# A change to a kernel

A Trainium2 kernel in raw Bass. Each change is traced through the code before it is run; then its result is given, and at the end why.

## The inputs

From the reference program:

~~~python
D_MODEL = 1024
BATCH = 1
SEQ = 512
DEPTH = 1
DEC_BATCH = 8
DEC_SEQ = 1
PAST_LEN = 4096
PAGE_SIZE = 128
N_META = 16
MLA_HEADS = 8
Q_LORA = 384
KV_LORA = 256
NOPE_DIM = 64
ROPE_DIM = 32
V_DIM = 64
ROPE_THETA = 10000.0
Q_BLOCK = 128
RET_HEADS = 4
RET_DK = 128
RET_DV = 128
RET_CHUNK = 128
D_FF = 2816
CONV_W = 3
LN_EPS = 1e-5
RMS_EPS = 1e-6
ALPHA = (2 * DEPTH) ** 0.25
BETA = (8 * DEPTH) ** -0.25
IN_SIZES = (Q_LORA, KV_LORA, ROPE_DIM, RET_HEADS * RET_DK, RET_HEADS * RET_DK, RET_HEADS * RET_DV, RET_HEADS * RET_DV, D_MODEL, D_MODEL)
N_IN = Q_LORA + KV_LORA + ROPE_DIM + 2 * RET_HEADS * RET_DK + 2 * RET_HEADS * RET_DV + 2 * D_MODEL
kernel_name = 'mla_retention_convffn_hybrid_step'
~~~

The reference program's inputs, by name, type and shape:

~~~text
x_prompt: float32 [1, 512, 1024]
x_sample: float32 [8, 1, 1024]
cache_kv_latent: float32 [1, 320, 128, 256]
cache_k_rope: float32 [1, 320, 128, 32]
state_retention: float32 [1, 8, 4, 128, 128]
state_ffn_conv: float32 [1, 8, 2, 2816]
page_table: int32 [8, 32]
meta_tokens: float32 [16, 1024]
ln0_g: float32 [1024]
ln0_b: float32 [1024]
w_in: float32 [1, 1024, 4768]
q_norm_g: float32 [1, 384]
kv_norm_g: float32 [1, 256]
w_uq: float32 [1, 384, 8, 96]
w_uk: float32 [1, 256, 8, 64]
w_uv: float32 [1, 256, 8, 64]
ret_gn_g: float32 [1, 512]
w_attn_out: float32 [1, 512, 1024]
w_ret_out: float32 [1, 512, 1024]
w_o: float32 [1, 1024, 1024]
ln1_g: float32 [1, 1024]
ln1_b: float32 [1, 1024]
w_ffn_in: float32 [1, 1024, 5632]
conv_w: float32 [1, 3, 2816]
conv_b: float32 [1, 2816]
w_ffn_out: float32 [1, 2816, 1024]
ln2_g: float32 [1, 1024]
ln2_b: float32 [1, 1024]
~~~

## The kernel

This version passes the check below. Parts that the changes do not touch are left out, as marked.

~~~python
from contextlib import ExitStack, contextmanager
import numpy as np
import concourse.bass as bass
from concourse import mybir
ALU = mybir.AluOpType
ACT = mybir.ActivationFunctionType
F32 = mybir.dt.float32
F32R = mybir.dt.float32r
I32 = mybir.dt.int32
AX = mybir.AxisListType.X
P = 128
D = 1024
KT = D // P
SEQ, META, DEC = 512, 16, 8
COLS = DEC + META + SEQ
HALF = COLS // 2
T0 = DEC + META
# ... lines 18 to 23 left out
HEADS, NOPE, ROPE, VD = 8, 64, 32, 64
# ... lines 25 to 27 left out
DFF = 2816
FT = DFF // P
PAGE, NPAGES = 128, 32
PAST = PAGE * NPAGES
NCH = 8
# ... lines 33 to 39 left out
SLOT_W = 256
FFN_TILES = (12, 10)
def tile_cols(t):
    return (0, T0) if t == 0 else (T0 + P * (t - 1), P)
def live_tile(t):
    return (0, LT0) if t == 0 else (LT0 + P * (t - 1), P)
def shape_constants():
# ... lines 47 to 54 left out
    mc, ms = rope_rows(ROPE // 2)
# ... lines 56 to 94 left out
class Count:
    def __init__(self, sem, step=1, start=0):
        self.sem, self.step, self.n, self.term, self.inside = sem, step, start, 0, False
    def add(self, k=1):
        assert not k or not Count.looping or self.inside, f"not declared in the loop: {self.sem}"
        self.n += k
    def after(self, k=1):
        self.add(k)
        assert self.n > 0, f"a wait against zero: {self.sem}"
        return self.term + self.n * self.step
# ... lines 105 to 118 left out
        c.term, c.inside = 0, False
def build(nc, ins, outs):
    ctx = ExitStack()
    with ctx:
        consts = {k: nc.inline_tensor(v, name=k + "_const") for k, v in shape_constants().items()}
        sems = {}
        def sem(name):
            sems[name] = ctx.enter_context(nc.semaphore(name))
            return sems[name]
# ... lines 128 to 134 left out
        XH = fixed("x_hi", [P, KT, COLS], F32R)
        XL = fixed("x_lo", [P, KT, COLS], F32R)
        RAW = fixed("w_raw", [P, 2, 8, SLOT_W])
        WH = fixed("w_hi", [P, 2, 8, SLOT_W], F32R)
        WL = fixed("w_lo", [P, 2, 8, SLOT_W], F32R)
# ... lines 140 to 146 left out
        SQ = fixed("square_consts", [P, 5, P])
        SMALL = fixed("small_consts", [P, 94])
        VT = fixed("vectors_T", [P, 9])
        CV = fixed("conv_T", [P, 88])
        PV = fixed("conv_prev_T", [P, FT, 2 * DEC])
# ... lines 152 to 161 left out
        IDX = fixed("page_rows", [P, DEC, NCH + 1], I32)
        IDX2 = fixed("page_pair_rows", [P, DEC, NCH // 2], I32)
# ... lines 164 to 169 left out
            assert off % 32 == 0, name
            return nc.alloc_sbuf_tensor_at(name, shape, dt, offset=base + arena + off)
        def plan(start, *items):
            got, off = [], start
            for name, shape, *dt in items:
                got.append(at(name, off, shape, *dt))
                off += -(-int(np.prod(shape[1:])) * 4 // 32) * 32
            return got, off
# ... lines 178 to 184 stand in the diff
            ("rk", [P, COLS]), ("rv", [P, COLS]), ("rg", [P, COLS]), ("rot_swap", [P, COLS]),
            ("rot_tmp", [P, COLS]), ("rq_dec", [P, 4, P]), ("k_dec", [P, NT, P]), ("v_tok", [P, NT, P]),
            ("k_tok0", [P, P]), ("v_blocks", [P, DEC, P], F32R), ("inner", [P, 4, P]), ("inner0", [P, T0]),
            ("states", [P, NT, P]), ("state_s", [P, DEC, P]), ("o_T", [P, COLS]), ("o_cent", [P, COLS]),
            ("o_sq", [P, COLS]), ("o_rstd", [P, COLS]))
        (KS, VS, QBL, SOUT), _ = plan(
            101152, ("k_stack", [P, P], F32R), ("v_stack", [P, P], F32R), ("q_diag", [P, DEC, 32]), ("state_rows", [P, P]))
        (QN, CNT, MR, QSQ, RIN, TQ), e2 = plan(
            0, ("q_lat", [P, 3, COLS]), ("c_lat", [P, 2, COLS]), ("mla_rope", [P, COLS]), ("lat_sq", [P, 3, COLS]),
            ("lat_rms", [P, COLS]), ("rope_tmp", [P, 2, COLS]))
        assert e2 <= e0
        (CTOK, _, KTB, _, KRT, KRO, UQ, UK), e2 = plan(
            32768, ("c_tok", [P, NT, KVL]), ("gap0", [P, 944]), ("k_heads", [P, 2, COLS]), ("gap1", [P, 1200]),
            ("k_rope_T", [P, COLS]), ("k_rope_tok", [P, NT, ROPE]), ("w_uq", [P, 3, 2, P]), ("w_uk", [P, 2, P]))
        (QT, _, VB, UKT, SG, _), e2 = plan(
# ... lines 200 to 203 left out
        (PGC,), _ = plan(0, ("pages_c", [P, 2, NPAGES, KVL]))
        (_, CTX, QAB, UV), e3b = plan(e3, ("gap5", [P, 392]), ("c_tok0", [T0, KVL]), ("q_abs", [P, 2, DEC, HEADS]), ("w_uv", [P, 2, 512]))
# ... lines 206 to 211 left out
        (QRP,), _ = plan(102752, ("q_spread", [P, DEC, 9, HEADS]))
# ... lines 213 to 224 left out
        (BH, BL, _, GWR, GWA), e5 = plan(
            0, ("ret_hi", [P, 4, LCOLS], F32R), ("ret_lo", [P, 4, LCOLS], F32R), ("gap4", [P, 8 * DEAD]), ("gated_ret", [P, 2, 2, LCOLS]),
            ("gated", [P, 2, LCOLS]))
# ... lines 228 to 232 left out
        XS = at("x_sum_T", 84000, [P, KT, COLS])
# ... lines 234 to 240 left out
        (TH, TL, HX), _ = plan(e6, ("x_sums_hi", [P, 4, 4, LHALF], F32R), ("x_sums_lo", [P, 4, 4, LHALF], F32R),
                               ("w_sum_hi5", [P, 4, P], F32R))
# ... lines 243 to 246 left out
        PS = ctx.enter_context(nc.psum_tensor("PS", [P, 8, 512], F32))
# ... lines 248 to 255 left out
        def head_space(hh, lo, n, rows=P):
            return PS[0:rows, 4 + 2 * hh:6 + 2 * hh, :].rearrange("p a b -> p (a b)")[:, lo:lo + n]
        def score_width(t):
            return META + P * t if t else META
        xT_scr = nc.dram_tensor("x_T_scratch", (P, KT, COLS), F32, kind="Internal").ap()
        g_scr = nc.dram_tensor("gate_scratch", (2, KT, P, LCOLS), F32, kind="Internal").ap()
        s_free = [sem(f"psum_free{p}") for p in range(4)]
        s_fa = [sem(f"psum_full_for_act{p}") for p in range(4)]
        s_fd = [sem(f"psum_full_for_dve{p}") for p in range(4)]
        s_act, s_dve, s_pool = sem("act_own_order"), sem("dve_own_order"), sem("pool_own_order")
# ... lines 266 to 272 stand in the diff
                 "head_w_landed proj_done q_heads_ready uk_T_ready scores_full nmax_ready exp_ready "
                 "probs_ready probs_turned probs_back attn_done gate_full gate_stored0 gate_stored1 "
                 "kr_landed idx_in gate_free0 gate_free1 idx_ready rope_pages0 rope_pages1 rope_turned "
                 "page_turned q_spread half_scored q_staged parts_back "
# ... lines 277 to 293 stand in the diff
        w_in = ins["w_in"][0].rearrange("(k p) n -> p k n", p=P)
        w_ffi = ins["w_ffn_in"][0].rearrange("(k p) n -> p k n", p=P)
        w_ffo = ins["w_ffn_out"][0].rearrange("(k p) n -> p k n", p=P)
        w_ao = ins["w_attn_out"][0].rearrange("(k p) n -> p k n", p=P)
        w_ro = ins["w_ret_out"][0].rearrange("(k p) n -> p k n", p=P)
        w_o = ins["w_o"][0].rearrange("(k p) n -> p k n", p=P)
        w_uq = ins["w_uq"][0].rearrange("(k p) h n -> p k h n", p=P)
        w_uk = ins["w_uk"][0].rearrange("(k p) h n -> p k (h n)", p=P)
        w_uv = ins["w_uv"][0].rearrange("(k p) h n -> p k (h n)", p=P)
# ... lines 303 to 305 left out
        N_MERGE = N_GATE + 8
# ... lines 307 to 313 left out
        COL_A, COL_B = slice(0, T0 + 2 * P), slice(T0 + 2 * P, COLS)
# ... lines 315 to 338 left out
        def place(n, nk=8):
            if N_MERGE <= n < N_MERGE + 4 and nk == 4:
                k0 = 4 * ((n - N_MERGE) % 2)
                return buf(N_MERGE), slice(k0, k0 + 4)
            return buf(n), slice(0, nk)
        QUARTERS = quarter_homes()
# ... lines 345 to 360 left out
        def _(sp):
# ... lines 362 to 365 left out
            def slot(par, parts, first=False):
                if not first:
                    sp.wait_ge(raw_free.sem, raw_free.after())
                for dst, src in parts:
                    sp.dma_start(dst, src).then_inc(s_win[par], 16)
# ... lines 371 to 374 left out
            sp.dma_start(XK[0:DEC, 0, :], ins["x_sample"][:, 0, :]).then_inc(s_x[0], 16)
            sp.dma_start(XK[DEC:T0, 0, :], ins["meta_tokens"]).then_inc(s_x[0], 16)
            for t in range(1, 3):
                sp.dma_start(XK[:, t, :], ins["x_prompt"][0, P * (t - 1):P * t, :]).then_inc(s_x[t], 16)
            cols_slot(0, w_in, OFF_RK, OFF_RV, first=True)
            for t in range(3, NT):
                sp.dma_start(XK[:, t, :], ins["x_prompt"][0, P * (t - 1):P * t, :]).then_inc(s_x[t], 16)
            cols_slot(1, w_in, OFF_RQ, OFF_RG, first=True)
            c2 = S["consts2_landed"]
            sp.dma_start(RR[:], consts["ret_rope"].ap()).then_inc(c2, 16)
            sp.dma_start(HC[:], consts["ret_head"].ap()).then_inc(c2, 16)
            sp.dma_start(SMALL[:], consts["small"].ap()).then_inc(c2, 16)
            sp.dma_start(CN[:].rearrange("p a b -> p (a b)"),
                         ins["state_ffn_conv"][0].rearrange("b j f -> (b j) f")).then_inc(c2, 16)
# ... lines 389 to 405 left out
            sp.wait_ge(S["x_feat"], 2)
            sp.wait_ge(S["x_feat_dve"], 3)
            sp.dma_start(xT_scr, XS[:]).then_inc(S["x_tok_stored"], 16)
# ... lines 409 to 422 left out
            sp.dma_start(MR[64:P, :], consts["mla_rope"].ap()).then_inc(S["idx_in"], 16)
# ... lines 424 to 435 left out
            def store(dst, src):
                sp.dma_start(dst, src).then_inc(S["out_stored"], 16)
# ... lines 438 to 473 left out
            sp.wait_ge(s_done, N_MERGE + 6)
# ... lines 475 to 478 left out
            for j, name in enumerate(("ln1_g", "ln1_b")):
                sp.dma_start(GB1[:, j, :], ins[name][0].partition_broadcast(P)).then_inc(S["gb_landed"], 16)
# ... lines 481 to 485 left out
            for part, nf in enumerate(FFN_TILES):
# ... lines 487 to 496 left out
                else:
                    for j, (jj, s) in enumerate(Y_SLOTS):
                        cols_slot(no + j, w_ffo, jj * 2 * P, jj * 2 * P + P, hk, f0 + hk * s)
                        if j == 3:
                            sp.wait_ge(S["y_first"], 1)
# ... lines 502 to 521 left out
        def _(pool):
            chain = Count(S["pool_own_order"])
            turned = Count(S["ln_turned"])
# ... lines 525 to 546 left out
            for b in range(1, DEC):
                for c in range(0, NCH, 2):
                    if b >= 3:
                        pool.wait_ge(S["pv_chunk"], (b - 3) * NCH + c + 2)
                    pool.sem_inc(S["go_on"])
                    turned = (b - 1) * NCH + c
                    if turned > 0:
                        pool.wait_ge(S["page_turned"], turned)
# ... lines 555 to 560 left out
        def _(act):
            chain = Count(S["act_own_order"])
            landed = [Count(s_win[j], 16) for j in range(2)]
            reuse = Count(s_done)
            done = Count(s_done)
            fa = [Count(s_fa[p]) for p in range(4)]
            def hi(n, nk=8, first=False):
                par = buf(n)
                act.wait_ge(landed[par].sem, landed[par].after(2))
                if not first:
# ... lines 571 to 581 stand in the diff
                act.dma_start(VR[j * FT:(j + 1) * FT, 1, :],
                              ins["conv_w"][0, j].rearrange("(k p) -> k p", p=P)).then_inc(S["consts_landed"], 16)
            act.dma_start(VR[3 * FT:4 * FT, 1, :],
                          ins["conv_b"][0].rearrange("(k p) -> k p", p=P)).then_inc(S["consts_landed"], 16)
            stats, turned = Count(S["stats_ready"]), Count(S["ln_turned"])
            def deviation_of(t, tile=live_tile):
                r = tile(t)[1]
# ... lines 589 to 622 stand in the diff
                    ins_ = nc.scalar.activation(two(SW[lo:lo + 64, :]), pair(0, 64 - lo, 128 - lo), ACT.Copy,
                                                scale=scale)
                ins_.then_inc(S["swap_ready"], 1)
            def centred():
                act.wait_ge(fa[2].sem, fa[2].after())
                nc.scalar.activation(two(OC[:]), pair(2), ACT.Copy)
                nc.scalar.activation(two(OSQ[:]), pair(2), ACT.Square).then_inc(S["sq_ready"], 1)
            def deviation():
                act.wait_ge(fa[3].sem, fa[3].after())
                nc.scalar.activation(two(ORS[:]), pair(3), ACT.Sqrt, bias=EPS[:, 0:1]).then_inc(S["sd_ready"], 1)
            sample_rows = Count(S["sample_rows"])
            def sample_rows_back():
                act.wait_ge(sample_rows.sem, sample_rows.after())
                nc.scalar.activation(SOUT[:], PS[:, 6, 0:P], ACT.Copy).then_inc(S["rows_back"], 1)
            def ret_head(prev, n_next):
# ... lines 638 to 646 left out
                nc.scalar.activation(two(RV[:]), pair(1), ACT.Copy).then_inc(s_free[1], 1)
# ... lines 648 to 666 left out
            nc.scalar.activation(two(QN[:, 0, :]), pair(0), ACT.Copy).then_inc(s_free[0], 1)
            sample_rows_back()
            act.wait_ge(done.sem, done.after())
            nc.scalar.activation(two(QN[:, 1, :]), pair(1), ACT.Copy).then_inc(s_free[1], 1)
# ... lines 671 to 676 left out
            nc.scalar.activation(two(QN[:, 2, :]), pair(0), ACT.Copy).then_inc(s_free[0], 1)
# ... lines 678 to 686 left out
            nc.scalar.activation(two(CNT[:, 0, :]), pair(0), ACT.Copy).then_inc(s_free[0], 1)
            act.wait_ge(done.sem, done.after())
            nc.scalar.activation(two(CNT[:, 1, :]), pair(1), ACT.Copy).then_inc(chain.sem, 1)
# ... lines 690 to 702 left out
            def gate(g, p, full=False):
                s, m, half = g // 4, (g // 2) % 2, g % 2
# ... lines 705 to 718 left out
                ins_.then_inc(S[f"gate_free{half}"], 1)
# ... lines 720 to 807 left out
            def parts_back(a):
                act.wait_ge(scored.sem, scored.after())
                nc.scalar.activation(SPART[:, a, :], PS[:, 4 + a, 0:P], ACT.Copy).then_inc(S["parts_back"], 1)
            pv_full = Count(S["pv_full"])
            def outputs_back(b):
                act.wait_ge(pv_full.sem, pv_full.after())
                nc.scalar.activation(OPART[:], PS[:, pv_bank(b), :], ACT.Copy).then_inc(S["o_parts"], 1)
            def ret_hi():
                act.wait_ge(S["pv_chunk"], (DEC - 2) * NCH + 5)
                nc.scalar.activation(BH[:], BT[:, :, DEAD:], ACT.Copy).then_inc(S["ab_hi"], 1)
# ... lines 818 to 837 left out
            for k in (slice(0, 2), slice(2, 4)):
                nc.scalar.activation(AH[:, k], AT[:, k, DEAD:], ACT.Copy).then_inc(S["ab_hi"], 1)
            hi(N_MERGE + 3, 4)
            m_added = Count(S["m_added"])
            def merged_hi(jj):
                act.wait_ge(m_added.sem, m_added.after())
                nc.scalar.activation(MH[:, 2 * jj:2 * jj + 2, :], GWA[:], ACT.Copy, scale=0.5).then_inc(S["m_hi"], 1)
# ... lines 845 to 854 left out
            def row_hi(t):
                act.wait_ge(turned.sem, turned.after())
                cols, r = live_cols(t)
# ... lines 858 to 860 left out
                last.then_inc(S["x_hi_ready"], 1)
            def hi_behind(n, tiles):
                act.wait_ge(S["o_full"], tiles)
# ... lines 864 to 885 left out
            def conv_start(m, f):
# ... lines 887 to 891 left out
                nc.scalar.activation(AB[:, m, 2 + LHALF - DEC:], PS[:, 2 * m + 1, 0:LHALF], ACT.Copy).then_inc(chain.sem, 1)
# ... lines 893 to 895 left out
                nc.scalar.activation(css(f), PS[:, 2 * m, 0:DEC].rearrange("p (k r) -> p k r", k=2),
                                     ACT.Copy).then_inc(s_free[m], 1)
                act.wait_ge(chain.sem, chain.after(0))
                nc.scalar.activation(ACC[:, m, DEC:], AB[:, m, 0:LMETA + SEQ], ACT.Identity,
                                     scale=CV[:, bass.ds(f, 1)], bias=CV[:, bass.ds(f + 3 * FT, 1)])
# ... lines 901 to 903 left out
            for part, nf in enumerate(FFN_TILES):
# ... lines 905 to 909 left out
                def hidden_hi(i, m):
                    act.wait_ge(h_ready.sem, h_ready.after())
                    nc.scalar.activation(FH[:, bass.ds(i * 2 + m, 1), :].rearrange("p a c -> p (a c)"), GL[:, m],
                                         ACT.Copy).then_inc(S["h_hi"], 1)
# ... lines 914 to 929 left out
                def save(j, bank, products):
                    act.wait_ge(product.sem, product.after(products))
                    nc.scalar.activation(SV[:, j], PS[:, bank, 0:LHALF], ACT.Copy).then_inc(S["sum_saved"], 1)
                def next_quarters(n):
                    par = buf(n)
                    a11, a12, _, a22 = raw_quarters(par)
# ... lines 936 to 988 left out
            def hi_out(j):
                u = j // 2 - 1
                if j % 2 == 0:
                    act.wait_ge(S["y_first"], u + 1)
                else:
                    act.wait_ge(S["y_full"], 2 * u + 2 if u < 3 else 2 * u + 4)
# ... lines 995 to 1005 left out
        def _(dve):
# ... lines 1007 to 1023 left out
            std, x_hi = Count(S["std_ready"]), Count(S["x_hi_ready"])
# ... lines 1025 to 1027 left out
            def x_stats(t):
                r = tile_cols(t)[1]
                dve.wait_ge(s_x[t], 16 if t else 32)
                for j in range(2):
                    V.bn_stats(STAT[0:r, t, j, :], XK[0:r, t, 512 * j:512 * j + 512]).then_inc(chain.sem, 1)
                    chain.add()
                dve.wait_ge(chain.sem, chain.after(0))
                V.bn_aggr(MV[0:r, t, :], STAT[0:r, t, :, :].rearrange("p a b -> p (a b)")).then_inc(S["stats_ready"], 1)
                stats.add()
            def x_norm(t):
                r = tile_cols(t)[1]
                dve.wait_ge(std.sem, std.after())
                V.reciprocal(RSV[0:r, t:t + 1], SDV[0:r, t:t + 1]).then_inc(chain.sem, 1)
                dve.wait_ge(chain.sem, chain.after())
                V.tensor_scalar(XK[0:r, t, :], XK[0:r, t, :], MV[0:r, t, 0:1], RSV[0:r, t:t + 1], ALU.subtract, ALU.mult
# ... lines 1043 to 1084 stand in the diff
            final_stored = Count(S["final_state_stored"], 16)
            c2 = Count(S["consts2_landed"], 16)
            dve.wait_ge(c2.sem, c2.after(8))
            def rotate(dst, scale, s_out):
                dve.wait_ge(swap_ready.sem, swap_ready.after())
                V.tensor_tensor(TP[:], SW[:], RR[:, 1, :], ALU.mult)
                V.scalar_tensor_tensor(two(dst), pair(0), scale, two(RR[:, 0, :]), ALU.mult, ALU.mult).then_inc(chain.sem, 1)
                dve.wait_ge(chain.sem, chain.after())
                V.tensor_tensor(dst, dst, TP[:], ALU.add).then_inc(s_out, 1)
            def head_const(h, c0, n):
                return HC[:, bass.ds(h, 1), c0:c0 + n].rearrange("p a c -> p (a c)")
            C_KD, C_KD0, C_G1, C_GP = (2 * P + T0 + j for j in range(4))
            def outputs_back(h):
                dve.wait_ge(fd[3].sem, fd[3].after())
                V.tensor_copy(OT[:, DEC:T0], PS[:, 7, DEC:T0])
# ... lines 1100 to 1182 left out
            V.tensor_scalar(IDX[:, :, NCH], PTI[:], 4.0, SMALL[:, 24:25], ALU.mult, ALU.add).then_inc(S["idx_ready"], 1)
# ... lines 1184 to 1223 left out
            def tokens_back():
# ... lines 1225 to 1232 left out
                V.tensor_copy(KRO[0:T0, 0, :], PS[0:T0, 7, P:P + ROPE]).then_inc(S["tok_out_ready"], 1)
# ... lines 1234 to 1265 left out
            def attn_pair(p, final=False):
# ... lines 1267 to 1297 left out
                if final:
                    dve.wait_ge(s_done, N_GATE + 8)
# ... lines 1300 to 1304 left out
                V.tensor_copy(at_p[:, T0:], PS[:, 2, :]).then_inc(S["attn_done"], 1)
# ... lines 1306 to 1380 left out
            merge_full = Count(S["merge_full"])
            def merge_back(n, m, jj, dst):
                if m == 0:
                    dve.wait_ge(merge_full.sem, merge_full.after())
                else:
                    dve.wait_ge(s_done, n + 1)
# ... lines 1387 to 1394 left out
                V.scalar_tensor_tensor(two(dst[:, m]), two(GG[:, jj, 1 if ret else 0, m]), 1.0,
                                       live_pair(MERGE_PAIR[2 * (n - N_MERGE) + m]), ALU.add, ALU.mult
                                       ).then_inc(S["merge_taken"], 1)
            def merged(jj):
                dve.wait_ge(S["merge_taken"], (8, 12, 24, 28)[jj] // 2 + 2)
# ... lines 1400 to 1438 left out
            o_full = Count(S["o_full"])
            def o_back(j):
                dve.wait_ge(o_full.sem, o_full.after())
                c, n = (LIVE_A, j) if j < 8 else (LIVE_B, O_ORDER_B[j - 8])
                V.scalar_tensor_tensor(TT[:, n, c], XT[:, n, DEAD + c.start:DEAD + c.stop], ALPHA, PS[:, O_BANK[j % 4], 0:c.stop - c.start],
                                       ALU.mult, ALU.add).then_inc(S["o_taken"], 1)
            row_full = Count(S["row_full"])
            def row_stats(t, banks=(1, 3)):
                r = live_tile(t)[1]
                dve.wait_ge(row_full.sem, row_full.after())
# ... lines 1449 to 1452 left out
                V.bn_aggr(MV[0:r, t, :], STAT[0:r, t, :, :].rearrange("p a b -> p (a b)")).then_inc(S["stats_ready"], 1)
                dve.wait_ge(stats.sem, stats.after())
            def row_norm(t, banks=(1, 3), gb_=GB1, rows=0):
# ... lines 1456 to 1461 left out
                last.then_inc(S["row_taken"], 1)
# ... lines 1463 to 1465 left out
                dve.wait_ge(S["row_taken"], rows + t + 1)
                V.scalar_tensor_tensor(y, y, RSV[0:r, t:t + 1], gb_[0:r, 1, :], ALU.mult, ALU.add).then_inc(S["x_normed"], 1)
            def row_lo(t):
                c, r = live_cols(t)
                dve.wait_ge(x_hi.sem, x_hi.after())
# ... lines 1471 to 1474 left out
                last.then_inc(S["x_split"], 1)
# ... lines 1476 to 1517 left out
            first, gelu, h_hi = Count(S["conv_first"]), Count(S["gelu_done"]), Count(S["h_hi"])
            product, saved = Count(S["sum_product"]), Count(S["sum_saved"])
            quarter_hi, w_sum = Count(S["sums_hi"], start=1), Count(S["sums_ready"], start=4)
            def conv(m, f):
                dve.wait_ge(first.sem, first.after())
                V.scalar_tensor_tensor(ACC[:, m, DEC:], AB[:, m, 1:1 + LMETA + SEQ],
                                       CV[:, bass.ds(f + FT, 1)], ACC[:, m, DEC:], ALU.mult, ALU.add).then_inc(chain.sem, 1)
                chain.add()
                V.scalar_tensor_tensor(
                    ACC[:, m, 0:DEC], PV[:, bass.ds(f, 1), 1:2 * DEC:2].rearrange("p a c -> p (a c)"),
                    CV[:, bass.ds(f + FT, 1)], ACC[:, m, 0:DEC], ALU.mult, ALU.add).then_inc(chain.sem, 1)
# ... lines 1529 to 1534 left out
            for part, nf in enumerate(FFN_TILES):
# ... lines 1536 to 1576 left out
                def next_quarters(n):
# ... lines 1578 to 1584 left out
                    split, ready = S["sums_split"], S["sums_ready"]
# ... lines 1586 to 1655 left out
            y_full = Count(S["y_full"])
            def y_back(q):
                dve.wait_ge(y_full.sem, y_full.after())
                c, n = (LIVE_A, q) if q < 8 else (LIVE_B, O_ORDER_B[q - 8])
                V.tensor_tensor(TT[:, n, c], TT[:, n, c], PS[:, q % 4, 0:c.stop - c.start], ALU.add
                                ).then_inc(S["y_taken"], 1)
            def conv_rows():
                dve.wait_ge(fd[3].sem, fd[3].after())
                V.tensor_copy(CST[0:2 * FT, 0, :], PS[0:2 * FT, 6, 0:P]).then_inc(S["cst_ready"], 1)
                for k in range(2):
                    V.tensor_copy(CST[0:4 * FT, 1 + k, :], PS[0:4 * FT, 7, k * P:(k + 1) * P]).then_inc(S["cst_ready"], 1)
# ... lines 1667 to 1688 left out
            for t in range(3, NT):
                dve.wait_ge(row_full.sem, row_full.after())
# ... lines 1691 to 1694 left out
            for t in range(3, NT):
                dve.wait_ge(row_full.sem, row_full.after())
                V.bn_stats(STAT[:, t, 0, :], PS[:, 4 + 2 * (t % 2), :]).then_inc(chain.sem, 1)
                dve.wait_ge(chain.sem, chain.after())
                V.bn_aggr(MV[:, t, :], STAT[:, t, :, :].rearrange("p a b -> p (a b)")).then_inc(S["stats_ready"], 1)
# ... lines 1700 to 1702 left out
        def _(pe):
            T = nc.tensor
            free = [Count(s_free[p]) for p in range(4)]
            split = Count(s_wsplit)
            def tile(par, m, nk, xh, xl, k0, p, done=None, start=True, stop=True, halves=(0, 1), ks=None, n=HALF, kw=0):
                for k in ks or range(nk):
                    for w, xs in ((WH, (xh, xl)), (WL, (xh,))):
                        for j, x in enumerate(xs):
                            for half in halves:
                                bank = 2 * p + half
                                last = T.matmul(PS[:, bank, 0:n], w[:, par, kw + k, m * P:(m + 1) * P],
                                                x[:, k0 + k, half * n:(half + 1) * n],
                                                start=start and k == 0 and w is WH and j == 0,
                                                stop=stop and k == nk - 1 and w is WL)
                if done is not None:
                    last.then_inc(done, 1)
            def small(p, lhs, rhs, done):
                for half in range(2):
                    for i, (a, b) in enumerate(zip(lhs, rhs)):
# ... lines 1722 to 1778 stand in the diff
            def outputs():
                pe.wait_ge(inner.sem, inner.after())
                for t in range(1, NT):
                    out = PS[:, 6, P * (t - 1):P * t]
                    T.matmul(out, VTOK[:, t, :], INT[:, t - 1, :], start=True, stop=False)
                    T.matmul(out, RS[:, t - 1, :], RQD[:, t - 1, :], start=False, stop=True)
                T.matmul(PS[:, 7, 0:T0], VTOK[0:T0, 0, :], IN0[0:T0, :], start=True, stop=True).then_inc(s_fd[3], 1)
                for j in range(2):
                    last = T.matmul(PS[:, 4 + j, :], KS[0:96, :],
                                    VBLK[0:96, 4 * j:4 * j + 4, :].rearrange("p b v -> p (b v)"), start=True, stop=True)
                last.then_inc(s_fd[2], 1)
            def sample_out():
                pe.wait_ge(sn.sem, sn.after())
                for b in range(DEC):
                    rows_ = slice(32 * (b % 4), 32 * (b % 4) + 32)
                    last = T.matmul(PS[rows_, 6, 0:P], QBL[:, b, :], ST[:, b, :], start=b < 4, stop=b >= 4,
                                    skip_group_check=True)
                last.then_inc(S["sample_rows"], 1)
            rows_back = Count(S["rows_back"])
            def sample_sum():
                pe.wait_ge(rows_back.sem, rows_back.after())
                T.matmul(PS[:, 7, 32:32 + DEC], SOUT[:], SMALL[:, 58:58 + DEC], start=True, stop=True).then_inc(s_fd[3], 1)
# ... lines 1801 to 1806 left out
            def by_weights(lo_ready):
# ... lines 1808 to 1815 left out
                last.then_inc(s_fa[0], 1)
            def ret_head(prev):
                if prev:
                    ready = split.after()
                    pe.wait_ge(s_whi, ready)
                    by_weights(lambda: pe.wait_ge(split.sem, ready))
                    outputs()
                    pe.wait_ge(g_ready.sem, g_ready.after())
                    tile(0, 1, 8, XH, XL, 0, 1, ks=range(4))
                    sample_out()
                    tile(0, 1, 8, XH, XL, 0, 1, s_done, ks=range(4, 8))
# ... lines 1827 to 1830 left out
                    first_slot()
                pe.wait_ge(split.sem, split.after())
                pe.wait_ge(k_feat.sem, k_feat.after())
                tile(1, 0, 8, XH, XL, 0, 0, ks=range(2))
                if prev:
                    centre()
                tile(1, 0, 8, XH, XL, 0, 0, ks=range(2, 6))
                if prev:
# ... lines 1839 to 1844 stand in the diff
                    c, _ = evac_cols(t)
                    T.transpose(PS[:, 4, P * (t - 1):P * t], RK[:, c], IDENT)
                    last = T.transpose(PS[:, 5, P * (t - 1):P * t], RV[:, c], IDENT)
                last.then_inc(s_fd[2], 1)
                if prev:
                    pe.wait_ge(sd.sem, sd.after())
                else:
                    pe.wait_ge(free[3].sem, free[3].after())
                for j, x in enumerate((RK, RV)):
                    for g in range(3):
                        last = T.matmul(PS[32 * g:32 * g + 32, 6, P * j:P * (j + 1)], x[:, 0:32], IDENT, start=True, stop=True,
                                        skip_group_check=True)
                last.then_inc(s_fd[3], 1)
                tile(1, 1, 8, XH, XL, 0, 1, s_done)
                pe.wait_ge(tok.sem, tok.after())
                pe.wait_ge(q_feat.sem, q_feat.after())
                for t in range(1, NT):
                    c, _ = evac_cols(t)
                    T.matmul(PS[:, 4, P * (t - 1):P * t], RK[:, c], RQ[:, c], start=True, stop=True)
                    last = T.matmul(PS[:, 5, P * (t - 1):P * t], KDEC[:, t, :], VTOK[:, t, :], start=True, stop=True)
                last.then_inc(s_fd[2], 1)
                T.matmul(PS[0:T0, 6, 0:T0], RK[:, 0:T0], RQ[:, 0:T0], start=True, stop=True)
                T.matmul(PS[:, 6, P:2 * P], KDEC[0:T0, 0, :], VTOK[0:T0, 0, :], start=True, stop=True
                         ).then_inc(s_fd[3], 1)
# ... lines 1869 to 1873 left out
            pe.wait_ge(split.sem, split.after())
# ... lines 1875 to 1880 left out
            pe.wait_ge(split.sem, split.after())
# ... lines 1882 to 1891 left out
            pe.wait_ge(split.sem, split.after())
# ... lines 1893 to 1905 left out
            def gate(g, k_range=range(8), full=False):
                half = g % 2
                if 0 in k_range:
                    if g % 4 == 0:
                        pe.wait_ge(split.sem, split.after())
                    pe.wait_ge(gate_free[half].sem, gate_free[half].after())
# ... lines 1912 to 1918 left out
                if 7 in k_range:
                    last.then_inc(s_done if g % 4 == 3 else S["gate_full"], 1)
# ... lines 1921 to 1975 left out
            def turn_tokens():
                for t in range(1, NT):
                    c, _ = evac_cols(t)
# ... lines 1979 to 1981 left out
                last.then_inc(s_fd[2], 1)
                for j in range(2):
                    T.transpose(PS[0:T0, 6, j * P:(j + 1) * P], CNT[:, j, 0:T0], IDENT)
                for t in range(1, NT):
                    c, _ = evac_cols(t)
                    T.transpose(PS[:, 7, ROPE * (t - 1):ROPE * t], KRT[0:ROPE, c], IDENT[0:ROPE, 0:ROPE])
                T.transpose(PS[0:T0, 7, P:P + ROPE], KRT[0:ROPE, 0:T0], IDENT[0:ROPE, 0:ROPE]).then_inc(s_fd[3], 1)
            def attn_pair(p, first=False):
# ... lines 1990 to 2002 left out
                last.then_inc(s_fd[2], 1)
# ... lines 2004 to 2016 left out
                last.then_inc(s_fd[3], 1)
# ... lines 2018 to 2033 left out
                last.then_inc(s_fd[1], 1)
# ... lines 2035 to 2060 left out
            def score_half(b, a, ks=range(9)):
                par = b % 2
                if 0 in ks:
                    pe.wait_ge(S["page_turned"], b * NCH + 4 * a + 4)
# ... lines 2065 to 2087 left out
            def max_turn(par):
# ... lines 2089 to 2091 left out
                T.transpose(PS[0:8, 7, 0:P], SSM[:, par, 0:8], IDENT).then_inc(S["mx_turned"], 1)
# ... lines 2093 to 2155 left out
            def merge_tile(n, m, ks=range(4)):
                q = 2 * (n - N_MERGE) + m
                ret = n in (N_MERGE, N_MERGE + 1, N_MERGE + 4, N_MERGE + 5)
                if 0 in ks:
                    if m == 0:
                        pe.wait_ge(split.sem, split.after())
                    before = [j for j in range(q) if MERGE_PAIR[j] == MERGE_PAIR[q]]
                    if before:
                        pe.wait_ge(S["merge_taken"], before[-1] + 1)
                at_, rows = place(n, 4)
# ... lines 2166 to 2176 left out
            pe.wait_ge(split.sem, split.after())
# ... lines 2178 to 2182 left out
            first_terms(WH, BL).then_inc(S["merge_full"], 1)
# ... lines 2184 to 2210 left out
            def o_tile(n, m, j, ks=range(8)):
                if 0 in ks:
                    if j >= 4:
                        pe.wait_ge(S["o_taken"], j - 3)
                    else:
                        pe.wait_ge(S["merge_taken"], 13 + (0, 1, 2, 3)[j])
# ... lines 2217 to 2222 left out
                if 7 in ks:
                    last.then_inc(S["o_full"], 1)
                return last
            def row_back(t):
                if t:
                    pe.wait_ge(S["row_taken"], t)
# ... lines 2229 to 2294 left out
            for part, nf in enumerate(FFN_TILES):
# ... lines 2296 to 2303 left out
                def sum_product(j, xh, xl, bank, start, saves):
# ... lines 2305 to 2310 left out
                    hi_, lo_, _ = QUARTERS[part][j]
                    for k in range(4):
                        for w, xs in ((hi_, (xh, xl)), (lo_, (xh,))):
                            for i, x in enumerate(xs):
                                last = T.matmul(PS[:, bank, 0:LHALF], w[:, k, :], x[:, k], start=start and k == 0 and i == 0
                                                and w is hi_, stop=k == 3 and w is lo_, skip_group_check=True)
# ... lines 2317 to 2355 left out
            def conv_rows():
# ... lines 2357 to 2412 left out
def kernel(**inputs):
# ... lines 2414 to 2418 left out
    arrays, ins, outs = {}, {}, []
    for name in _INS:
        a = _np.ascontiguousarray(inputs[name])
        arrays[f"in_{name}_dram"] = a
        ins[name] = nc.dram_tensor(f"in_{name}_dram", a.shape, _mybir.dt.from_np(a.dtype), kind="ExternalInput").ap()
    for i, shape in enumerate(_OUTS):
        outs.append(nc.dram_tensor(f"out_{i}_dram", shape, _mybir.dt.float32, kind="ExternalOutput").ap())
# ... lines 2426 to 2428 left out
~~~

## The check

Each version is built for the chip and then run in the instruction-level simulator with its race detector on. The run must end, and the outputs must be finite and agree with the reference within bounds. A version can fail by a data race, a semaphore race, a deadlock, NaN or inf, wrong values, a read of memory that it has not written, or a refusal by the build. The simulator fills memory that was never written with NaN and refuses most reads of bytes that still belong to an earlier tile.

## Change 1, to the kernel above

~~~diff
--- before.py
+++ after.py
@@ -178,7 +178,7 @@
         IDENT, ONES, MEAN, CENTRE, CAUSAL = (SQ[:, j, :] for j in range(5))
         (XK,), e0 = plan(0, ("x_tok", [P, NT, D]))
         e0 = max(e0, 32768)
-        (VR, CN, LN0), _ = plan(e0 + 21760, ("vec_rows", [P, 2, P]), ("conv_rows", [16, 2, 1408]), ("ln0_T", [P, 2 * KT]))
+        (VR, CN, LN0), _ = plan(e0 + 21760, ("vec_rows", [P, 3, P]), ("conv_rows", [16, 2, 1408]), ("ln0_T", [P, 2 * KT]))
         (RR, HC, RQ, RK, RV, RG, SW, TP, RQD, KDEC, VTOK, KTOK0, VBLK, INT, IN0, RS, ST, OT, OC, OSQ,
          ORS), e1 = plan(
             e0, ("ret_rope", [P, 2, COLS]), ("ret_head", [P, RH, 2 * P + T0 + 8]), ("rq", [P, COLS]),
@@ -266,7 +266,7 @@
         s_win = [sem(f"weights_landed{j}") for j in range(2)]
         s_whi, s_wsplit, s_done = sem("weights_hi"), sem("weights_split"), sem("slot_done")
         s_x = [sem(f"x_landed{t}") for t in range(NT)]
-        names = ("consts_landed consts2_landed vectors_T_ready stats_ready std_ready "
+        names = ("unit_landed ln0_landed consts_landed consts2_landed vectors_T_ready stats_ready std_ready "
                  "x_normed ln_turned x_hi_ready x_split x_tok_stored swap_ready k_feat q_feat g_ready "
                  "head_done sn_ready state_landed state_stored inner_ready tok_ready ot_ready sq_ready "
                  "sd_ready x_moved final_state_stored lat_sq lat_sd lat_normed tok_out_ready out_stored "
@@ -277,17 +277,17 @@
                  "o_parts lat_turned s_full s_bank_free mx_ready mx_turned dg_ready "
                  "mx_spread exp_s sum_spread rs_ready pv_chunk pv_full olat_ready "
                  "ab_hi ab_split gates_back0 gates_back1 gates_back2 gates_back3 m_added m_hi m_split y_back "
-                 "ln0_ready x_feat x_feat_dve conv_turned conv_taken sample_rows rows_back merge_full merge_taken o_full o_taken row_full row_taken y_first y_full y_taken "
+                 "ln0_ready first_turned first_hi rows_turned x_feat x_feat_dve conv_turned conv_taken sample_rows rows_back merge_full merge_taken o_full o_taken row_full row_taken y_first y_full y_taken "
                  "gb_landed conv_first conv_acc gelu_done h_ready "
                  "h_hi cst_ready go_on rows_set "
                  "sum_product sum_saved sums_ready sums_hi sums_split").split()
         for n in names:
             sem(n)
-        s_pg = [[sem(f"pages_landed{j}_{c}") for c in range(2, NCH)] for j in range(2)]
-        s_pf = [[sem(f"first_pages_landed{j}_{c}") for c in range(2)] for j in range(3)]
+        s_pg = [[sem(f"pages_landed{j}_{c}") for c in range(2, NCH, 2)] for j in range(2)]
+        s_pf = [sem(f"first_pages_landed{j}") for j in range(3)]
         def page_sem(b, c):
             c -= c % 2
-            return s_pf[b % 3][c] if c < 2 else s_pg[b % 2][c - 2]
+            return s_pf[b % 3] if c < 2 else s_pg[b % 2][c // 2 - 1]
         def page_count(b, c):
             return b // 3 + 1 if c < 2 else b // 2 + 1
         S = sems
@@ -571,11 +571,13 @@
                     act.wait_ge(reuse.sem, reuse.after())
                 at_, ks = place(n, nk)
                 nc.scalar.activation(WH[:, at_, ks], RAW[:, at_, ks], ACT.Copy).then_inc(s_whi, 1)
-            act.dma_start(SQ[:], consts["square"].ap()).then_inc(S["consts_landed"], 16)
+            act.dma_start(SQ[:], consts["square"].ap()).then_inc(S["unit_landed"], 16)
+            for j, name in enumerate(("ln0_g", "ln0_b")):
+                act.dma_start(VR[KT * j:KT * (j + 1), 2, :], ins[name].rearrange("(k p) -> k p", p=P)
+                              ).then_inc(S["ln0_landed"], 16)
             row = 0
-            for name, k in (("q_norm_g", 3), ("kv_norm_g", 2), ("ret_gn_g", 4), ("ln0_g", 8), ("ln0_b", 8)):
-                rows_in = ins[name] if k == 8 else ins[name][0]
-                act.dma_start(VR[row:row + k, 0, :], rows_in.rearrange("(k p) -> k p", p=P)
+            for name, k in (("q_norm_g", 3), ("kv_norm_g", 2), ("ret_gn_g", 4)):
+                act.dma_start(VR[row:row + k, 0, :], ins[name][0].rearrange("(k p) -> k p", p=P)
                               ).then_inc(S["consts_landed"], 16)
                 row += k
             for j in range(3):
@@ -589,34 +591,41 @@
                 act.wait_ge(stats.sem, stats.after())
                 nc.scalar.activation(SDV[0:r, t:t + 1], MV[0:r, t, 1:2], ACT.Sqrt, bias=EPS[0:r, 0:1]
                                      ).then_inc(S["std_ready"], 1)
-            def feat(t0, t1):
-                cols = slice(tile_cols(t0)[0], sum(tile_cols(t1)))
+            def scaled(dst, k):
+                return nc.scalar.activation(dst, PS[:, 4 + k // 2, 256 * (k % 2):256 * (k % 2) + 256], ACT.Identity,
+                                            scale=LN0[:, k:k + 1], bias=LN0[:, KT + k:KT + k + 1])
+            def scaled_hi(ks, cols):
+                for k in ks:
+                    last = scaled(XH[:, k, cols], k)
+                last.then_inc(S["first_hi"], 1)
+            def scaled_raw(cols):
                 for k in range(4):
-                    last = nc.scalar.activation(XS[:, k, cols], PS[:, 4 + k // 2, 256 * (k % 2):256 * (k % 2) + 256],
-                                                ACT.Identity, scale=LN0[:, k:k + 1], bias=LN0[:, KT + k:KT + k + 1])
+                    last = scaled(XS[:, k, cols], k)
                 last.then_inc(S["x_feat"], 1)
-            def feat_hi(k0, cols):
-                nc.scalar.activation(XH[:, k0:k0 + 4, cols], XS[:, k0:k0 + 4, cols], ACT.Copy).then_inc(S["x_hi_ready"], 1)
             for t in range(3):
                 deviation_of(t, tile_cols)
             hi(0, first=True)
+            tiles_a, tiles_b = slice(T0, T0 + 2 * P), slice(T0 + 2 * P, COLS)
             act.wait_ge(S["ln0_ready"], 1)
-            act.wait_ge(turned.sem, turned.after(3))
-            feat(1, 2)
+            act.wait_ge(S["first_turned"], 3)
+            scaled_hi((0, 1), tiles_a)
             act.wait_ge(S["x_feat_dve"], 1)
-            act.wait_ge(S["x_feat"], 1)
-            feat_hi(0, COL_A)
-            act.wait_ge(S["x_feat_dve"], 2)
-            feat_hi(4, COL_A)
-            hi(1, first=True)
+            nc.scalar.activation(XH[:, :, 0:T0], XS[:, :, 0:T0], ACT.Copy).then_inc(S["first_hi"], 1)
+            scaled_hi((2, 3), tiles_a)
+            act.wait_ge(S["first_turned"], 4)
+            scaled_hi((4, 5), tiles_a)
+            scaled_hi((6, 7), tiles_a)
+            scaled_raw(tiles_a)
             deviation_of(3, tile_cols)
             deviation_of(4, tile_cols)
-            act.wait_ge(turned.sem, turned.after(2))
-            feat(3, 4)
-            act.wait_ge(S["x_feat"], 2)
-            feat_hi(0, COL_B)
-            act.wait_ge(S["x_feat_dve"], 3)
-            feat_hi(4, COL_B)
+            act.wait_ge(S["first_turned"], 7)
+            scaled_hi((0, 1), tiles_b)
+            scaled_hi((2, 3), tiles_b)
+            act.wait_ge(S["first_turned"], 8)
+            scaled_hi((4, 5), tiles_b)
+            scaled_hi((6, 7), tiles_b)
+            scaled_raw(tiles_b)
+            hi(1, first=True)
             k_feat, q_feat, head_done = Count(S["k_feat"]), Count(S["q_feat"]), Count(S["head_done"])
             def swap(scale):
                 for lo in (0, 64):
@@ -1043,42 +1052,45 @@
                                 ).then_inc(S["x_normed"], 1)
             def feat(ks, t0, t1):
                 cols = slice(tile_cols(t0)[0], sum(tile_cols(t1)))
-                dve.wait_ge(S["ln_turned"], t1 + 1)
+                dve.wait_ge(S["first_turned"], {0: 1, 2: 4, 4: 8}[t1])
                 for k in ks:
                     src = PS[:, 4 + k // 2, 256 * (k % 2):256 * (k % 2) + 256] if t0 else PS[:, 2, T0 * k:T0 * (k + 1)]
                     last = V.tensor_scalar(XS[:, k, cols], src, LN0[:, k:k + 1], LN0[:, KT + k:KT + k + 1], ALU.mult, ALU.add)
                 last.then_inc(S["x_feat_dve"], 1)
-            def feat_lo(k0, cols):
-                dve.wait_ge(x_hi.sem, x_hi.after())
+            def feat_lo(k0, cols, hi_made):
+                dve.wait_ge(S["first_hi"], hi_made)
                 V.tensor_tensor(XL[:, k0:k0 + 4, cols], XS[:, k0:k0 + 4, cols], XH[:, k0:k0 + 4, cols].bitcast(F32),
                                 ALU.subtract).then_inc(S["x_split"], 1)
-            x_stats(0)
-            x_stats(1)
-            x_norm(0)
-            x_norm(1)
-            x_stats(2)
+            for t in range(3):
+                x_stats(t)
             dve.wait_ge(fd[0].sem, fd[0].after())
-            V.tensor_copy(LN0[:], PS[:, 0, 9:9 + 2 * KT]).then_inc(S["ln0_ready"], 1)
-            x_norm(2)
-            V.tensor_copy(CV[:], PS[:, 1, 0:4 * FT])
-            V.tensor_copy(VT[:], PS[:, 0, 0:9]).then_inc(S["vectors_T_ready"], 1)
+            V.tensor_copy(LN0[:], PS[:, 3, 0:2 * KT]).then_inc(S["ln0_ready"], 1)
+            for t in range(3):
+                x_norm(t)
             dve.wait_ge(S["ln0_ready"], 1)
             feat(range(KT), 0, 0)
-            feat(range(4, KT), 1, 2)
             lo(0)
-            feat_lo(0, COL_A)
-            feat_lo(4, COL_A)
             x_stats(3)
             x_stats(4)
+            feat(range(4, KT), 1, 2)
             x_norm(3)
             x_norm(4)
+            dve.wait_ge(S["rows_turned"], 1)
+            V.tensor_copy(CV[:], PS[:, 1, 16:16 + 4 * FT])
+            V.tensor_copy(VT[:], PS[:, 1, 0:9]).then_inc(S["vectors_T_ready"], 1)
+            dve.wait_ge(S["x_feat"], 1)
+            feat_lo(0, COL_A, 3)
+            dve.wait_ge(S["x_feat_dve"], 2)
+            feat_lo(4, COL_A, 5)
             feat(range(4, KT), 3, 4)
-            feat_lo(0, COL_B)
-            feat_lo(4, COL_B)
+            dve.wait_ge(S["x_feat_dve"], 3)
+            feat_lo(4, COL_B, 9)
+            dve.wait_ge(S["x_feat"], 2)
+            feat_lo(0, COL_B, 9)
             vt = Count(S["vectors_T_ready"])
             dve.wait_ge(vt.sem, vt.after())
             dve.wait_ge(S["conv_turned"], 1)
-            V.tensor_copy(PV[:].rearrange("p f c -> p (f c)"), PS[:, 3, 0:2 * DEC * FT]).then_inc(S["conv_taken"], 1)
+            V.tensor_copy(PV[:].rearrange("p f c -> p (f c)"), PS[:, 7, 0:2 * DEC * FT]).then_inc(S["conv_taken"], 1)
             lo(1)
             swap_ready, q_feat = Count(S["swap_ready"]), Count(S["q_feat"])
             state_landed, sd_ready, g_ready = Count(S["state_landed"], 16), Count(S["sd_ready"]), Count(S["g_ready"])
@@ -1722,57 +1734,72 @@
                         last = T.matmul(PS[:, 2 * p + half, 0:HALF], a, b[:, half * HALF:(half + 1) * HALF],
                                         start=i == 0, stop=i == len(lhs) - 1)
                 last.then_inc(done, 1)
-            def x_forward(t):
-                pe.wait_ge(normed.sem, normed.after())
+            def x_forward(t, ks=range(KT)):
+                if ks[0] == 0:
+                    pe.wait_ge(normed.sem, normed.after())
                 r = tile_cols(t)[1]
-                for k in range(KT):
+                for k in ks:
                     out = PS[:, 4 + k // 2, 256 * (k % 2) + P * ((t - 1) % 2):256 * (k % 2) + P * ((t - 1) % 2) + P]
                     last = T.transpose(out if t else PS[:, 2, T0 * k:T0 * (k + 1)], XK[0:r, t, k * P:(k + 1) * P],
                                        IDENT[0:r, 0:r])
-                last.then_inc(S["ln_turned"], 1)
+                last.then_inc(S["first_turned"], 1)
             pe.sem_inc(s_free[0], 1)
             pe.sem_inc(s_free[1], 1)
             pe.sem_inc(s_free[2], 1)
             pe.sem_inc(s_free[3], 1)
             x_split, normed = Count(S["x_split"]), Count(S["x_normed"])
             c1, c2 = Count(S["consts_landed"], 16), Count(S["consts2_landed"], 16)
-            pe.wait_ge(c1.sem, c1.after(10))
-            T.transpose(PS[:, 0, 0:9 + 2 * KT], VR[0:9 + 2 * KT, 0, :], IDENT[0:9 + 2 * KT, 0:9 + 2 * KT])
-            T.transpose(PS[:, 1, 0:4 * FT], VR[0:4 * FT, 1, :], IDENT[0:4 * FT, 0:4 * FT]).then_inc(s_fd[0], 1)
-            for t in range(3):
-                x_forward(t)
+            pe.wait_ge(S["unit_landed"], 16)
+            pe.wait_ge(S["ln0_landed"], 32)
+            T.transpose(PS[:, 3, 0:2 * KT], VR[0:2 * KT, 2, :], IDENT[0:2 * KT, 0:2 * KT]).then_inc(s_fd[0], 1)
+            x_forward(0)
+            x_forward(1)
+            x_forward(2, range(4))
+            x_forward(2, range(4, KT))
+            pe.wait_ge(c1.sem, c1.after(7))
+            T.transpose(PS[:, 1, 0:9], VR[0:9, 0, :], IDENT[0:9, 0:9])
+            T.transpose(PS[:, 1, 16:16 + 4 * FT], VR[0:4 * FT, 1, :], IDENT[0:4 * FT, 0:4 * FT]).then_inc(S["rows_turned"], 1)
             def first_slot():
-                def terms(w, x, ks):
+                def term(w, x, ks, half, ms):
                     for k in ks:
-                        T.matmul(PS[:, 0, 0:HALF], w[:, 0, k, 0:P], x[:, k, 0:HALF], start=k == 0 and w is WH and x is XH,
-                                 stop=k == 7 and x is XL)
+                        for m in ms:
+                            last = T.matmul(PS[:, 2 * m + half, 0:HALF], w[:, 0, k, m * P:(m + 1) * P],
+                                            x[:, k, half * HALF:(half + 1) * HALF], start=k == 0 and w is WH and x is XH,
+                                            stop=k == 7 and x is XL)
+                    return last
+                pe.wait_ge(S["x_feat_dve"], 1)
+                for k0, made in ((0, 2), (2, 3), (4, 4), (6, 5)):
+                    pe.wait_ge(S["first_hi"], made)
+                    term(WH, XH, range(k0, k0 + 2), 0, (0, 1))
+                pe.wait_ge(split.sem, split.after())
+                term(WL, XH, range(8), 0, (0, 1))
+                pe.wait_ge(S["x_feat"], 1)
+                x_forward(3, range(4))
+                pe.wait_ge(S["x_feat_dve"], 2)
+                x_forward(3, range(4, KT))
+                x_forward(4, range(4))
+                x_forward(4, range(4, KT))
+                for k0 in (0, 4):
+                    pe.wait_ge(x_split.sem, x_split.after())
+                    term(WH, XL, range(k0, k0 + 4), 0, (0, 1))
                 pe.wait_ge(S["vectors_T_ready"], 1)
-                for k0 in (0, 4):
-                    ks = range(k0, k0 + 4)
-                    pe.wait_ge(S["x_hi_ready"], 1 + k0 // 4)
-                    terms(WH, XH, ks)
-                    if k0 == 0:
-                        pe.wait_ge(split.sem, split.after())
-                    terms(WL, XH, ks)
-                    pe.wait_ge(x_split.sem, x_split.after())
-                    terms(WH, XL, ks)
-                pe.wait_ge(S["x_feat"], 1)
-                pe.wait_ge(S["x_feat_dve"], 2)
-                x_forward(3)
-                tile(0, 1, 8, XH, XL, 0, 1, halves=(0,), ks=range(4))
-                x_forward(4)
-                tile(0, 1, 8, XH, XL, 0, 1, halves=(0,), ks=range(4, 8))
+                pe.wait_ge(S["ln0_ready"], 1)
+                for k0, made in ((0, 6), (2, 7), (4, 8), (6, 9)):
+                    pe.wait_ge(S["first_hi"], made)
+                    term(WH, XH, range(k0, k0 + 2), 1, (0, 1))
+                term(WL, XH, range(8), 1, (0,))
+                pe.wait_ge(S["x_feat_dve"], 3)
                 pe.wait_ge(c2.sem, c2.after(8))
                 rows = CN[:].rearrange("p a b -> p (a b)")
                 for f in range(FT):
-                    last = T.transpose(PS[:, 3, 16 * f:16 * f + 16], rows[:, f * P:(f + 1) * P], IDENT[0:16, 0:16])
+                    last = T.transpose(PS[:, 7, 16 * f:16 * f + 16], rows[:, f * P:(f + 1) * P], IDENT[0:16, 0:16])
                 last.then_inc(S["conv_turned"], 1)
                 pe.wait_ge(x_split.sem, x_split.after())
-                tile(0, 0, 8, XH, XL, 0, 0, halves=(1,), ks=range(4))
+                term(WH, XL, range(4, 8), 1, (0,))
                 pe.wait_ge(x_split.sem, x_split.after())
-                tile(0, 0, 8, XH, XL, 0, 0, s_fa[0], halves=(1,), ks=range(4, 8))
-                pe.wait_ge(S["conv_taken"], 1)
-                tile(0, 1, 8, XH, XL, 0, 1, s_done, halves=(1,))
+                term(WH, XL, range(4), 1, (0,)).then_inc(s_fa[0], 1)
+                term(WL, XH, range(8), 1, (1,))
+                term(WH, XL, range(8), 1, (1,)).then_inc(s_done, 1)
             k_feat, q_feat, g_ready = Count(S["k_feat"]), Count(S["q_feat"]), Count(S["g_ready"])
             inner, sn, ot = Count(S["inner_ready"]), Count(S["sn_ready"]), Count(S["ot_ready"])
             sq, sd, tok = Count(S["sq_ready"]), Count(S["sd_ready"]), Count(S["tok_ready"])
@@ -1839,6 +1866,8 @@
                     variance()
                 tile(1, 0, 8, XH, XL, 0, 0, s_fa[0], ks=range(6, 8))
                 if not prev:
+                    pe.wait_ge(S["conv_taken"], 1)
+                    pe.wait_ge(S["x_feat"], 2)
                     pe.wait_ge(free[2].sem, free[2].after())
                 pe.wait_ge(free[1].sem, free[1].after())
                 for t in range(1, NT):
~~~

### Trace

1. The hunks in order.
 - `VR` grows from `[P, 2, P]` to `[P, 3, P]`; `CN` and `LN0` slide 512 bytes.
 - Five semaphores are added: `unit_landed`, `ln0_landed`, `first_turned`, `first_hi`, `rows_turned`. `s_pg` goes from 12 to 6 and `s_pf` from 6 to 3.
 - ScalarE: constant DMAs are split over three semaphores. `scaled_hi` writes `XH` from PSUM banks 4-7, `scaled_raw` writes `XS` k 0-3, and `hi(1)` moves later.
 - VectorE: new order of statistics, `feat`, `feat_lo` and vector copies; sources move to banks 3, 1 and 7.
 - TensorE: `x_forward` is split by k, `first_slot` is rewritten, conv rows go to bank 7.
 - `ret_head`: waits on `conv_taken` and `x_feat` 2.

2. Does the `VR` growth hit live data? The plan starts at 32768+21760 = 54528, just after `rot_tmp`. `VR` ends at 56064, `CN` (11264 bytes) at 67328, `LN0` at 67392. By the printed sizes these lie over `rq_dec`, `k_dec`, `v_tok`, `k_tok0`, `v_blocks` and `inner` (66304 to 68352). `LN0` was already inside `inner`. Its last ScalarE reader is the second `scaled_raw`, and VectorE waits `x_feat` 2 before head work. `CN` is read by TensorE before `conv_turned`, which VectorE waits for. No new early overlap appears.

3. Page semaphores: `c` is made even, so `c // 2 - 1` gives 0, 1, 2 for c = 2, 4, 6, within three entries. `s_pf[b % 3]` keeps the c = 0 semaphore. The net semaphore count falls by four.

4. Constant counts. `consts_landed` now gets 3 + 3 + 1 = 7 DMAs, and TensorE waits `c1.after(7)`. `unit_landed` 16 covers `SQ`; `ln0_landed` 32 is the full total of two DMAs, so no partial completion satisfies it. `VR[0:16, 2, :]` is fully written before its transpose into bank 3.

5. Do the old counters still agree? `x_forward` no longer increments `ln_turned`, and ScalarE's `after(3)` and `after(2)` are both gone. `x_hi_ready` loses four increments and VectorE's four `x_hi.after()` calls. `x_split` still gets four increments for four TensorE waits, in the order low A, high A, high B, low B; TensorE consumes `range(0,4)`, `range(4,8)`, then `range(4,8)` and `range(4)` for half 1. These match. Pool builds a `Count` on `ln_turned`; no wait on it is in the printed lines.

6. `first_hi` by hand: k 0-1 A gives 1, the T0 columns 2, k 2-3 gives 3, k 4-5 gives 4, k 6-7 gives 5; B gives 6 to 9. TensorE asks for 2, 3, 4, 5, then 6 to 9, each matching its k pair. `feat_lo(0, COL_A, 3)` also has `x_feat` 1; its T0 part of `XS` is covered because increment 2 follows ScalarE's wait on `x_feat_dve` 1. `feat_lo(4, COL_A, 5)` waits `x_feat_dve` 2. The B calls wait 9, with `x_feat_dve` 3 or `x_feat` 2. No unwritten `XH` or `XS` is read.

7. Is there a cycle? `first_turned` goes 1, 2, 3, 4 for tiles 0, 1 and the halves of 2. ScalarE reaches `scaled_raw` for A with nothing from tile 3, then makes the deviations of 3 and 4. VectorE runs `feat` A, then `x_norm(3)` and `x_norm(4)`. TensorE signalled `rows_turned` before `first_slot`, so `feat_lo` can run. `x_forward(3)` needs `normed` and `x_feat` 1, both coming; increments 5 to 8 free the B evacuation. No deadlock.

8. TensorE bank reuse. Bank 2 is rewritten after `x_feat_dve` 1, bank 1 after `vectors_T_ready`, bank 3 after `ln0_ready`. Banks 4-5 for tile 3 follow `x_feat` 1, when ScalarE has finished all reads of A. Banks 6-7 follow `x_feat_dve` 2. Bank 7 for conv rows follows `first_hi` 9 and `x_feat_dve` 3. TensorE against each reader is ordered.

9. Are the two readers ordered with each other? Before, ScalarE read k 0-3 (banks 4-5) and VectorE k 4-7 (banks 6-7). Now ScalarE also runs `scaled_hi((4, 5), tiles_a)` and `scaled_hi((6, 7), tiles_a)`, reading `PS[:, 4 + k // 2, ...]`, that is banks 6 and 7, after `first_turned` 4. VectorE's `feat(range(4, KT), 1, 2)` waits `{0: 1, 2: 4, 4: 8}[t1]` = 4 and reads the same 256-column pieces of banks 6 and 7 over all 128 partitions. Neither waits on the other: VectorE's first `first_hi` wait comes in `feat_lo`, after this `feat`; ScalarE's waits there are `first_turned` and `x_feat_dve` 1, which VectorE raises before this `feat`. The pair is open.

10. The same pair recurs for B: both sides wait for `first_turned` 8, ScalarE for k 4-7, VectorE in `feat(range(4, KT), 3, 4)`. ScalarE first runs k 0-3 from value 7, which shifts timing but orders nothing. The Trainium skill's PSUM page says ScalarE-read with VectorE-read on one bank and quadrant raises `PSUM_COLLISION` and returns wrong data, with no arbitration. This is a bank conflict by that rule.

11. A second suspicion: `term` sets `stop=k == 7 and x is XL`. For half 1, m 0, `range(4, 8)` runs first, so `stop` is given at k = 7 and k 0-3 follow with `start=False, stop=False` and no `skip_group_check`. The PSUM page says `last_mm` has no effect on the written bits, so the sums remain right. Whether a group check objects is not shown; `sum_product`, which can pass `start=False`, carries `skip_group_check=True`. It stays possible, not shown.

12. Remaining operands: ScalarE reads fp32 PSUM with `[P, 1]` scale and bias and writes SBUF; VectorE copies from one PSUM input. All are legal. `WH` of slot 0 is made by `hi(0)`, ahead of every `first_hi` increment on ScalarE's FIFO.

13. Weighing: counts, layout and TensorE ordering close. The fault met first would be the unordered ScalarE and VectorE reads of banks 6 and 7 at tiles 1-2, before the odd `stop` order in half 1. If the detector ignores read against read, a pass is likely. The forecast is a PSUM bank conflict.

Verdict before the run: it fails with a data race (chance of passing: 42 in 100).

### Result

The version failed with a data race.

~~~text
PsumBankConflict: PSUM bank conflict (core 0): DVE READ(PS) and the earlier Activation READ(PS) both use PSUM bank 6, partitions 0-31, and nothing orders them: the earlier instruction is Activation instruction #21 and engine DVE is only synchronized with Activation instructions through #14.
Prior Instruction I-890 : ACT Activation out=[dt.float32r@x_hi_49_set+2704:[[4288, 128], [1, 256]]] in=[dt.float32@PS_set+3328:[[4096, 128], [1, 256]], dt.float32@ln0_T_81_set+13:[[16, 128], [1, 1]], dt.float32@ln0_T_81_set+5:[[16, 128], [1, 1]], 0] func=ActivationFunctionType.Identity  update:S[first_hi]++1
Current Instruction I-2207 : DVE TensorScalarPtr wait:S[first_turned]>=4 out=[dt.float32@x_sum_T_158_set+2168:[[4288, 128], [1, 256]]] in=[dt.float32@PS_set+3072:[[4096, 128], [1, 256]], dt.float32@ln0_T_81_set+4:[[16, 128], [1, 1]], dt.float32@ln0_T_81_set+12:[[16, 128], [1, 1]]] op0=AluOpType.mult reverse0=False op1=AluOpType.add reverse1=False apply_transpose=False is_tensor_scalar_addr=False is_scalar_tensor_tensor=False is_tensor_tensor_scan=False negate_second_output=False 
~~~

## Trying a fix

Step 9 found this: I-890 is `scaled_hi((4, 5), tiles_a)` at k = 5, I-2207 is VectorE's `feat` at k = 4, both in bank 6. Step 10 names the twin for tiles 3-4. `feat` must wait for `first_hi` 5 and 9, after ScalarE's last reads there.

~~~diff
--- before.py
+++ after.py
@@ -1054,4 +1054,6 @@
                 cols = slice(tile_cols(t0)[0], sum(tile_cols(t1)))
                 dve.wait_ge(S["first_turned"], {0: 1, 2: 4, 4: 8}[t1])
+                if t0:
+                    dve.wait_ge(S["first_hi"], {2: 5, 4: 9}[t1])
                 for k in ks:
                     src = PS[:, 4 + k // 2, 256 * (k % 2):256 * (k % 2) + 256] if t0 else PS[:, 2, T0 * k:T0 * (k + 1)]
~~~

Values 5 and 9 follow every ScalarE read of banks 6 and 7; `scaled_raw` then reads banks 4 and 5 only. ScalarE reaches 5 with only `x_feat_dve` 1, and 9 with `x_feat_dve` 2 and both normalised tiles, all earlier on VectorE, so no cycle arises. Remaining risk: the early `stop` in half 1, and left-out users of `ln_turned` or of the moved `CN` and `LN0`. Chance of passing: 82 in 100.

The patched version stopped with an error in the simulator.

~~~text
RuntimeError: I-4460: start=False matmul into PS outside an open accumulation group in that PSUM bank (none started, already stopped, or the data belongs to another group): missing start=True?
~~~

### A second try, on top of the first

The run no longer reports the bank conflict; the first fault is gone and another that it hid now shows. The message says that I-4460, a `start=False` matmul, writes `PS` outside an open accumulation group. The message gives no bank; the code points to bank 1. There `term(WH, XL, range(4, 8), 1, (0,))` runs first, and `stop=k == 7 and x is XL` closes the group at k = 7. Then `term(WH, XL, range(4), 1, (0,))` adds k 0-3 to the closed group. The change's reversed order for that half set this off, as step 11 suspected. The repair must put `stop` on the last matmul issued, k = 3. An `end` argument does so, keeps the `feat_lo` order and leaves the check on. Every other XL sequence ends at k = 7.

~~~diff
--- before.py
+++ after.py
@@ -1763,10 +1763,10 @@
             T.transpose(PS[:, 1, 16:16 + 4 * FT], VR[0:4 * FT, 1, :], IDENT[0:4 * FT, 0:4 * FT]).then_inc(S["rows_turned"], 1)
             def first_slot():
-                def term(w, x, ks, half, ms):
+                def term(w, x, ks, half, ms, end=7):
                     for k in ks:
                         for m in ms:
                             last = T.matmul(PS[:, 2 * m + half, 0:HALF], w[:, 0, k, m * P:(m + 1) * P],
                                             x[:, k, half * HALF:(half + 1) * HALF], start=k == 0 and w is WH and x is XH,
-                                            stop=k == 7 and x is XL)
+                                            stop=k == end and x is XL)
                     return last
                 pe.wait_ge(S["x_feat_dve"], 1)
@@ -1798,7 +1798,7 @@
                 last.then_inc(S["conv_turned"], 1)
                 pe.wait_ge(x_split.sem, x_split.after())
-                term(WH, XL, range(4, 8), 1, (0,))
+                term(WH, XL, range(4, 8), 1, (0,), 3)
                 pe.wait_ge(x_split.sem, x_split.after())
-                term(WH, XL, range(4), 1, (0,)).then_inc(s_fa[0], 1)
+                term(WH, XL, range(4), 1, (0,), 3).then_inc(s_fa[0], 1)
                 term(WL, XH, range(8), 1, (1,))
                 term(WH, XL, range(8), 1, (1,)).then_inc(s_done, 1)
~~~

With `end` 3 the call over k 4-7 never stops the group, and the call over k 0-3 closes it just before `s_fa[0]` is raised. Banks 0, 2 and 3 keep their stop at k = 7, their last term. No wait, count or address changes. The remaining risk is a later fault hidden so far, such as a left-out use of `ln_turned`, or an early write over the moved `CN` or `LN0`. Chance of passing: 86 in 100.

The patched version passed the check.

The pass confirms both repairs together; the wait at value 9 was not tested alone, and the patched version was not run on a chip. The patch cures the fault, giving up the overlap of VectorE's `feat` with ScalarE's `scaled_hi` reads for both tile pairs. "with only `x_feat_dve` 1" is too narrow: ScalarE also waits for `stats_ready`, `ln0_ready`, slot 0's weights and `first_turned` 4.

## Why change 1 failed

The rule is the Trainium skill's PSUM page: two different engines that access one bank and quadrant at the same time collide, read against read included. The chip raises an error, and colliding reads mostly return wrong data. On a chip the values read could be wrong whenever the reads overlap; that was not run.

In the kernel before change 1 ScalarE read k 0-3 (banks 4-5) and VectorE k 4-7 (banks 6-7), so the two engines' shared wait on the turned tiles did no harm.

The second fault falls under another rule, the simulator's: a `start=False` matmul without `skip_group_check` must add to an accumulation group that is still open, so there `stop` belongs on the last matmul issued, not on the highest k. Before the change each half's terms were issued with k = 7 last. As the same page gives `last_mm` no effect on the chip, the early `stop` alone would not change the sums there.

The trace in hindsight. The forecast was right. Step 9 decided it and holds. Step 10 adds the same pair at value 8; the message names only the pair at value 4, so the second follows from the code and was not shown by a run.

The first result settles the doubt in step 13 whether the detector counts read against read: it does. The second settles step 11: the `stop` order let the build pass and was refused in the simulator, a fault that the bank conflict had hidden. Step 13 weighed the two in the order in which they then showed. Its sentence that a pass is likely if the detector ignores read against read is wrong: the early `stop` would still have ended the run with an error.

Step 5 left open Pool's `Count` on `ln_turned`; the patched version passes without any edit there.

To carry over. When a change gives an engine new accesses to PSUM, list for each bank and quadrant every other engine that reads or writes it, and find the wait that orders the two; two readers released by one semaphore value are not ordered with each other by it. When it reorders the terms of a sum, check that `stop` still falls on the last matmul issued.
